# A change to a kernel

A Trainium2 kernel in Tile for eight cores. Each change is traced through the code before it is run; then its result is given, and at the end why.

## The inputs

From the reference program:

~~~python
D_MODEL = 1024
BATCH = 1
SEQ = 1024
DEPTH = 1
CTX_LEN = 256
GRID_W = 64
HEAD_DIM = 64
GQA_HEADS = 8
GQA_KV_HEADS = 2
GQA_GROUP = GQA_HEADS // GQA_KV_HEADS
DIFF_HEADS = 4
DIFF_V_DIM = 2 * HEAD_DIM
MIX_WIDTH = GQA_HEADS * HEAD_DIM + DIFF_HEADS * DIFF_V_DIM
A_Q_COLS = GQA_HEADS * HEAD_DIM
A_KV_COLS = GQA_KV_HEADS * HEAD_DIM
B_QK_COLS = DIFF_HEADS * 2 * HEAD_DIM
B_V_COLS = DIFF_HEADS * DIFF_V_DIM
QKV_COLS = A_Q_COLS + 2 * A_KV_COLS + 2 * B_QK_COLS + B_V_COLS
Q_BLOCK = 128
ROPE_THETA = 10000.0
N_EXPERTS = 32
TOP_K = 4
D_FF = D_MODEL
SWIGLU_ALPHA = 1.702
SWIGLU_LIMIT = 7.0
EXPERT_BLOCK = 128
N_MOD = 6
EPS = 1e-6
kernel_name = 'hybrid_gqa_diffattn_moe_dit_layer'
_drawn_inputs = setup_float32
def setup_float32(seed: int = 0) -> dict:
    key = jax.random.key(0)
    ks = jax.random.split(key, 21)
    f32 = jnp.float32
    nrm = lambda k, shape, s: jax.random.normal(k, shape, f32) * s
    return {
        'x': nrm(ks[0], (BATCH, SEQ, D_MODEL), 1.0),
        'c': nrm(ks[1], (BATCH, D_MODEL), 1.0),
        'ctx': nrm(ks[2], (BATCH, CTX_LEN, D_MODEL), 1.0),
        'c_ctx': nrm(ks[3], (D_MODEL,), 1.0),
        'w_ada': nrm(ks[4], (DEPTH, D_MODEL, N_MOD * D_MODEL), 0.5 * D_MODEL ** -0.5),
        'b_ada': nrm(ks[5], (DEPTH, N_MOD * D_MODEL), 0.02),
        'g_attn': 1.0 + nrm(ks[6], (DEPTH, D_MODEL), 0.05),
        'w_qkv': nrm(ks[7], (DEPTH, D_MODEL, QKV_COLS), D_MODEL ** -0.5),
        'gqa_q_norm': 1.0 + nrm(ks[8], (DEPTH, HEAD_DIM), 0.05),
        'gqa_k_norm': 1.0 + nrm(ks[9], (DEPTH, HEAD_DIM), 0.05),
        'diff_lambda': nrm(ks[10], (DEPTH, 4, HEAD_DIM), 0.1),
        'diff_subln': 1.0 + nrm(ks[11], (DEPTH, DIFF_V_DIM), 0.05),
        'w_o': nrm(ks[12], (DEPTH, MIX_WIDTH, D_MODEL), MIX_WIDTH ** -0.5),
        'g_ffn': 1.0 + nrm(ks[13], (DEPTH, D_MODEL), 0.05),
        'w_router': nrm(ks[14], (DEPTH, D_MODEL, N_EXPERTS), D_MODEL ** -0.5),
        'b_router': nrm(ks[15], (DEPTH, N_EXPERTS), 0.01),
        'w_in': nrm(ks[16], (DEPTH, N_EXPERTS, D_MODEL, 2 * D_FF), D_MODEL ** -0.5),
        'b_in': nrm(ks[17], (DEPTH, N_EXPERTS, 2 * D_FF), 0.02),
        'w_out': nrm(ks[18], (DEPTH, N_EXPERTS, D_FF, D_MODEL), D_FF ** -0.5),
        'b_out': nrm(ks[19], (DEPTH, N_EXPERTS, D_MODEL), 0.02),
        'g_final': 1.0 + nrm(ks[20], (D_MODEL,), 0.05),
    }
def setup_float32(seed=0):
    import zlib
    import numpy as np
    out = dict(_drawn_inputs(seed))
    spreads = {}
    factors = {'g_attn': 5.981,
     'gqa_q_norm': 8.0,
     'gqa_k_norm': 8.0,
     'diff_lambda': 3.655,
     'diff_subln': 3.831,
     'b_router': 21.079,
     'b_in': 23.407,
     'b_out': 29.661,
     'g_ffn': 3.292}
    for name, (base, spread) in spreads.items():
        noise = np.random.default_rng([zlib.crc32(name.encode()), seed]).standard_normal(out[name].shape)
        drawn = base * np.exp(spread * noise) if base else spread * noise
        out[name] = __import__('jax').numpy.asarray(drawn.astype(out[name].dtype))
    for name, factor in factors.items():
        out[name] = (out[name] * factor).astype(out[name].dtype)
    return out
def setup_inputs():
    return {k: jnp.asarray(v).astype(jnp.bfloat16) for k, v in setup_float32(0).items()}
~~~

## The kernel

This version passes the check below. Parts that the changes do not touch are left out, as marked.

~~~python
import math
import numpy as np
import concourse.bass as bass
from concourse import mybir
from concourse.engine_type import EngineType
F32 = mybir.dt.float32
BF = mybir.dt.bfloat16
FR = mybir.dt.float32r
F16 = mybir.dt.float16
U32 = mybir.dt.uint32
I32 = mybir.dt.int32
ALU = mybir.AluOpType
AF = mybir.ActivationFunctionType
AX = mybir.AxisListType
GROUPS = [list(range(8))]
EPS = 1e-6
TL = 64
CAP = 128 + TL
def input_shard_spec():
    ex = ("core_a", "core_b", "hbm")
    return {
        "w_in": (None, ex, None, None),
        "b_in": (None, ex, None),
        "w_out": (None, ex, None, None),
        "b_out": (None, ex, None),
    }
def _tables():
    rows = 1024 // 64
    row = np.repeat(np.arange(rows, dtype=np.float32), 64)
    col = np.tile(np.arange(64, dtype=np.float32), rows)
    inv = 10000.0 ** (-np.arange(16, dtype=np.float32) / 16)
    ang = np.stack([row[:, None] * inv, col[:, None] * inv], axis=1).astype(np.float32)
    cos, sin = np.cos(ang), np.sin(ang)
    c = np.stack([cos, cos], axis=2).reshape(1024, 64)
    s = np.stack([-sin, sin], axis=2).reshape(1024, 64)
    f = lambda a: a.reshape(8, 128, 64).transpose(1, 0, 2).reshape(128, 512)
    return np.concatenate([f(c), f(s)], axis=1).astype(np.float32)
def _consts():
    p = np.arange(128, dtype=np.float32)[:, None]
    j = np.tile(np.arange(8, dtype=np.float32)[None, :], (128, 1))
    one = np.ones_like(p)
    h, t = p // 64, p % 64
    return np.concatenate(
        [
            np.eye(128, dtype=np.float32),
            np.tile(np.arange(1, CAP + 1, dtype=np.float32)[None, :], (128, 1)),
# ... lines 47 to 57 left out
        ],
        axis=1,
    ).astype(np.float32)
def kernel(tc, ins, outs):
    nc = tc.nc
    V, A, P, T, S = nc.vector, nc.scalar, nc.gpsimd, nc.tensor, nc.sync
# ... lines 64 to 70 left out
    NCST = 128 + CAP + 128 + 17 + 6 + 6
    modrow_d = nc.dram_tensor("modrow", [32, 128], F32)
    h2_d = nc.dram_tensor("h2all", [1024, 1024], BF)
    y_d = nc.dram_tensor("ypart", [1280, 1024], BF)
    with tc.sbuf_pool(name="arena", bufs=1) as ar, tc.sbuf_pool(name="sm", bufs=1) as sm, tc.sbuf_pool(
        name="wk", bufs=2
    ) as wk:
        def at(name, shape, dt, off):
            return ar.tile(shape, dt, name=name, tag=name, offset=off)
        x_sb = at("x_sb", [128, 10, 1024], BF, 0)
        xT = at("xT", [128, 8, 1280], FR, 20480)
        wx = at("wx", [128, 8, 448], FR, 61440)
# ... lines 83 to 85 left out
        TC = at("TC", [128, 8, 2, 64], F32, 113152)
        TS = at("TS", [128, 8, 2, 64], F32, 117248)
        wa1 = at("wa1", [128, 8, 256], BF, 127488)
        wa2 = at("wa2", [128, 8, 512], BF, 131584)
        qk = at("qk", [128, 10, 4, 64], FR, 143872)
        qT = [at(f"qT{c}", [128, 1024], FR, 154272 + 4096 * c) for c in range(2)]
        kT = [at(f"kT{c}", [128, 1280], FR, 162464 + 5120 * c) for c in range(2)]
        vec = sm.tile([18, 128], BF, name="vec")
        vec2 = sm.tile([76, 128], BF, name="vec2")
        gq = sm.tile([128, 2, 64], BF, name="gq")
        idf = sm.tile([128, 128], F32, name="idf")
        xo = sm.tile([128, 1024], BF, name="xo")
        tabs = at("tabs", [128, 2, 8, 64], F32, 139776)
        cst = sm.tile([128, NCST - 128], F32, name="cst")
        dl = sm.tile([128, 4, 64], BF, name="dl")
        subg = sm.tile([128, 128], BF, name="subg")
        brt = sm.tile([128, 32], BF, name="brt")
        wrt = sm.tile([128, 8, 32], BF, name="wrt")
        idb = sm.tile([128, 128], BF, name="idb")
        idr = sm.tile([128, 128], FR, name="idr")
        idh = sm.tile([128, 128], F16, name="idh")
        trih = sm.tile([128, 128], F16, name="trih")
        onesh = sm.tile([128, 128], F16, name="onesh")
        half = sm.tile([128, 32], F32, name="half")
        zt = at("zt", [128, 1024], BF, 121344)
        warm = sm.tile([128, 1], F32, name="warm")
# ... lines 112 to 116 left out
        vcol = sm.tile([128, 76], F32, name="vcol")
        vc = sm.tile([128, 18], F32, name="vc")
        va = sm.tile([128, 10, 65], F16, name="va")
        vb = sm.tile([128, 10, 129], F16, name="vb")
        lam = sm.tile([128, 1], F32, name="lam")
        ss = sm.tile([128, 10], F32, name="ss")
        rs = sm.tile([128, 10], F32, name="rs")
        mods = sm.tile([128, 8, 5], F32, name="mods")
        m2r = sm.tile([4, 128], F32, name="m2r")
        av = sm.tile([128, 2, 8], F32, name="av")
        shh = sm.tile([128, 2, 8], F16, name="shh")
        bx = at("bx", [128, 448], F32, 123392)
        bc = at("bc", [128, 384], F32, 125184)
        s2 = sm.tile([128, 10, 2], F32, name="s2")
        r2 = sm.tile([128, 10, 2], F32, name="r2")
        mxp = sm.tile([128, 2, 8, 2], F32, name="mxp")
        mxb = sm.tile([128, 16 + 128], BF, name="mxb")
        m1x = sm.tile([128, 5], F32, name="m1x")
        def rsqrt(dst, src, n, scale):
            tmp = wk.tile([128, n], F32, name="rsq", tag=f"rsq{n}")
            V.tensor_scalar(tmp[:], src, scale, EPS, op0=ALU.mult, op1=ALU.add)
            return P.tensor_tensor(dst, tmp[:], half[:, 0:n], ALU.pow)
        pid = S.partition_id()
        kv = pid // 4
        dh = pid // 2
        wo = at("wo", [128, 8, 1024], BF, 20480)
        rowb = at("rowb", [128, 4, 1024], F32, 36864)
        boutb = at("boutb", [128, 4, 1024], BF, 53248)
        x1 = at("x1", [128, 1024], F32, 61440)
        gff = at("gff", [128, 1024], BF, 65536)
        gfi = at("gfi", [128, 1024], BF, 67584)
        chunks = {}
        def wsrc(e, kind, h):
            if kind < 2:
                return w_in[e, :, kind * 1024 + h * 512 : kind * 1024 + h * 512 + 512].rearrange("(k p) c -> p k c", p=128)
            return w_out[e, h * 512 : h * 512 + 512, :].rearrange("(k p) c -> p k c", p=128)
        def wshape(kind):
            return [128, 8, 512] if kind < 2 else [128, 4, 1024]
        wlist = [(e, kind, h) for e in range(4) for kind, h in ((0, 0), (1, 0), (0, 1), (1, 1), (2, 0), (2, 1))]
        def load_weights(i0, i1):
            for i in range(i0, i1):
                e, kind, h = wlist[i]
                chunks[wlist[i]] = at(f"wc{i}", wshape(kind), BF, 69632 + 8192 * (i % 10))
                S.dma_start(out=chunks[wlist[i]][:], in_=wsrc(e, kind, h))
        def pool_late(*fs):
            with tc.issue_after(last_pool[0].ins):
                for f in fs:
                    f()
        last_pool = [None]
        ORDER = {EngineType.PE, EngineType.Activation, EngineType.DVE, EngineType.SP}
        with tc.manual_schedule(engines=ORDER):
# ... lines 168 to 174 left out
            S.dma_start(out=xo[:], in_=x_in[bass.ds(pid * 128, 128), :])
            A.dma_start(out=x_sb[:, 0:2, :], in_=ctx_in.rearrange("(t p) d -> p t d", p=128))
            wqv = w_qkv.rearrange("(k p) c -> p k c", p=128)
            def wq_load(lo, w, src):
                return S.dma_start(out=wq[:, :, lo : lo + w], in_=wqv[:, :, bass.ds(src, w)])
# ... lines 180 to 182 left out
            wq_load(256, 64, kv * 64 + 640)
            wq_load(320, 128, dh * 128 + 1792)
            V.memset(warm[:], 0.0)
            V.memset(s2[:], 1.0)
            A.activation(warm[:], warm[:], AF.Exp)
            P.memset(half[:], -0.5)
            P.memset(onesh[:], 1.0)
            P.memset(zt[:], 0.0)
            for c in range(2):
                V.memset(qT[c][64:128, :].bitcast(F32), 0.0)
                P.memset(kT[c][64:128, :].bitcast(F32), 1.0)
            V.tensor_copy(idb[:], idf[:])
            V.tensor_copy(idr[:], idf[:])
            psa = tc.psum_pool(name="psa", bufs=1, reuse_waits="tile")
            pp = psa.__enter__()
            banks = dict(tp=(0, 1), mm=(2, 7), qkv=(3, 4), tq=(5, 6), sp=(0, 2), st=(4, 5, 6), s3=(4, 5, 6, 0, 1), th=(7,), pe=(2, 3, 0, 1), fl=(5,), a=(7,), b=(0, 1), h=(2, 3), c=(4,))
            turn = {}
            def pt_(name, shape, dt, tag):
                k = turn[tag] = turn.get(tag, -1) + 1
                bk = banks[tag]
                return pp.tile(shape, dt, name=f"{name}_{tag}{k}", tag=f"{name}_{tag}{k}", offset=2048 * bk[k % len(bk)])
            vps = pt_("vps", [128, 18], BF, "tp")
            T.transpose(vps[:], vec[:], idb[0:18, 0:18])
            V.tensor_copy(vc[:], vps[:])
            e1 = sm.tile([128, 16], F32, name="e1")
            A.activation(e1[:], vc[:, 0:16], AF.Exp, scale=-1.0)
            V.tensor_scalar(e1[:], e1[:], 1.0, None, op0=ALU.add)
            V.reciprocal(e1[:], e1[:])
            sf = sm.tile([128, 2, 8], F32, name="sf")
            V.tensor_tensor(sf[:].rearrange("p v k -> p (v k)"), vc[:, 0:16], e1[:], ALU.mult)
            sc4 = sm.tile([128, 8, 4], BF, name="sc4")
# ... lines 214 to 216 left out
            )
            mp = pt_("mp", [128, 2, 4], F32, "mm")
            for i in range(2):
                for k in range(8):
                    T.matmul(mp[:, i, :], wa1[:, k, i * 128 : i * 128 + 128], sc4[:, k, :], start=k == 0, stop=k == 7)
            m1s = sm.tile([128, 2, 4], F32, name="m1s")
# ... lines 223 to 232 left out
            tc.add_manual_dep(
# ... lines 234 to 239 left out
            for i in range(4):
                S.dma_start(
                    out=x_sb[:, 2 + 2 * i : 4 + 2 * i, :],
                    in_=x_in[256 * i : 256 * i + 256, :].rearrange("(t p) d -> p t d", p=128),
                )
# ... lines 245 to 253 left out
            S.dma_start(out=brt[:], in_=ins["b_router"][0].partition_broadcast(128))
            S.dma_start(out=wrt[:], in_=ins["w_router"][0].rearrange("(k p) c -> p k c", p=128))
            S.dma_start(
                out=y_d[:, :].rearrange("(a p) d -> p a d", p=128), in_=zt[:].unsqueeze(1).to_broadcast([128, 10, 1024])
            )
            P.memset(va[:, :, 64:65], 1.0)
            P.memset(vb[:, :, 128:129], 1.0)
            P.memset(mxb[:], 0.0)
            P.tensor_copy(idh[:], idf[:])
            def xpose(t):
                tp = pt_("tp", [128, 8, 128], BF, "tp")
                for k in range(8):
                    T.transpose(tp[:, k, :], x_sb[:, t, k * 128 : k * 128 + 128], idb[:])
                (V.tensor_copy if t in (1, 4, 8) else A.copy)(xT[:, :, t * 128 : t * 128 + 128], tp[:])
            for t in range(2):
                xpose(t)
            for t in range(2):
                A.activation(scr[:], x_sb[:, t, :], AF.Square, accum_out=ss[:, t : t + 1])
            gps = pt_("gps", [128, 8], BF, "tp")
            T.transpose(gps[:], vec2[0:8, :], idb[0:8, 0:8])
            V.tensor_copy(vcol[:, 0:8], gps[:])
            md = sm.tile([128, 16, 2], F32, name="md")
# ... lines 276 to 281 left out
            def bias(v, bt, c0):
                bp = pt_("bp", [128, 448], F32, "mm")
                for k in range(8):
                    T.matmul(
                        bp[:, 0 : 448 - c0],
                        shh[:, v, k : k + 1].to_broadcast([128, 128]),
                        wq[:, k, c0:448],
                        start=k == 0,
                        stop=k == 7,
                    )
                V.tensor_copy(bt[:], bp[:, 0 : 448 - c0]) if v else A.copy(bt[:], bp[:, 0 : 448 - c0])
            bias(1, bc, 64)
            for k in range(8):
                if k % 3 != 2:
                    A.mul(wcx[:, k, :], wq[:, k, 64:448], av[:, 1, k : k + 1])
                else:
                    V.tensor_scalar(wcx[:, k, :], wq[:, k, 64:448], av[:, 1, k : k + 1], None, op0=ALU.mult)
            bias(0, bx, 0)
            for k in range(8):
                if k < 2:
                    wxi = P.tensor_scalar(wx[:, k, :], wq[:, k, :], av[:, 0, k : k + 1], None, op0=ALU.mult)
                elif k < 5:
                    V.tensor_scalar(wx[:, k, :], wq[:, k, :], av[:, 0, k : k + 1], None, op0=ALU.mult)
                else:
                    A.mul(wx[:, k, :], wq[:, k, :], av[:, 0, k : k + 1])
            with tc.issue_after(wxi.ins):
# ... lines 308 to 321 left out
            ev = [0]
            def heads_t(t0, t1, chs, tag="tq"):
                n = t1 - t0
                for ch in chs:
                    tq = pt_("tq", [128, 512], F32, tag)
                    for j in range(n):
                        T.matmul(tq[0:64, j * 128 : j * 128 + 128], qk[:, t0 + j, ch, :], idr[:], start=True, stop=True)
                    off = (t0 if ch % 2 else t0 - 2) * 128
                    dst = (kT if ch % 2 else qT)[ch // 2]
                    A.copy(dst[0:64, off : off + n * 128], tq[0:64, 0 : n * 128])
            def rope(t0, half_, tab_c, tab_s, mid=None):
                c0 = 128 * half_
                t1_ = at(f"ropa{t0}{half_}", [128, 4, 128], F32, 12288 if half_ else (0, 12288)[t0 // 6])
                t2_ = at(f"ropb{t0}{half_}", [128, 4, 128], F32, 14336 if half_ else (2048, 14336)[t0 // 6])
                rr = rows[:, t0 : t0 + 4, c0 : c0 + 128]
                last_pool[0] = P.tensor_tensor(
# ... lines 338 to 342 left out
                if half_:
# ... lines 344 to 346 left out
                    for h in range(2):
                        for c in range(2):
                            V.tensor_tensor(o5[:, :, c, :, h, :], r5[:, :, c, :, 1 - h, :], s5[:, :, :, h, :], ALU.mult)
                else:
                    r5 = rr.rearrange("p t (b h f) -> p t b h f", h=2, f=16)
                    o5 = t2_[:].rearrange("p t (b h f) -> p t b h f", h=2, f=16)
# ... lines 353 to 363 left out
            jk = sm.tile([128, 64], F32, name="jk")
            def project(t):
                c0 = 64 if t < 2 else 0
                w = wcx if t < 2 else wx
                ps = pt_("ps", [128, 448], F32, "qkv")
                for k in range(8):
                    T.matmul(ps[:, 0 : 448 - c0], xT[:, k, t * 128 : t * 128 + 128], w[:, k, :], start=k == 0, stop=k == 7)
                V.scalar_tensor_tensor(
                    rows[:, t, c0:448],
                    ps[:, 0 : 448 - c0],
                    rs[:, t : t + 1],
                    (bc if t < 2 else bx)[:],
                    op0=ALU.mult,
                    op1=ALU.add,
                )
                for c in range(1 if t < 2 else 0, 2):
                    A.activation(jk[:], rv[:, t, c, :], AF.Square, accum_out=s2[:, t, c : c + 1])
            def norms(t0, t1):
                rsqrt(
                    r2[:, t0:t1].rearrange("p a b -> p (a b)"),
                    s2[:, t0:t1].rearrange("p a b -> p (a b)"),
                    2 * (t1 - t0),
                    1.0 / 64,
                )
            def rope_b(t0):
                u = t0 - 2
                rope(t0, 1, tabs[:, 0, u : u + 4].unsqueeze(2).to_broadcast([128, 4, 2, 64]), tabs[:, 1, u : u + 4])
            def rope_a(t0, mid=None):
                u = t0 - 2
                nv = rv[:, t0 : t0 + 4, 0:2, :]
                V.tensor_tensor(nv, nv, r2[:, t0 : t0 + 4].unsqueeze(3).to_broadcast([128, 4, 2, 64]), ALU.mult)
                rope(t0, 0, TC[:, u : u + 4], TS[:, u : u + 4], mid)
            def values(t0, t1):
                P.tensor_copy(va[:, t0:t1, 0:64], rv[:, t0:t1, 4, :])
                A.copy(vb[:, t0:t1, 0:128], rows[:, t0:t1, 320:448])
# ... lines 399 to 416 left out
            project(4)
            vps2f = pt_("vps2f", [128, 68], F32, "mm")
            T.matmul(vps2f[:], vec2[:], idb[0:76, 8:76], start=True, stop=True)
            V.tensor_copy(vcol[:, 8:76], vps2f[:])
            mp2 = pt_("mp2", [128, 4, 2], F32, "mm")
            for i in range(4):
                for k in range(8):
                    T.matmul(mp2[:, i, :], wa2[:, k, i * 128 : i * 128 + 128], sc4[:, k, 0:4:2], start=k == 0, stop=k == 7)
            m2s = sm.tile([128, 4, 2], F32, name="m2s")
            V.tensor_copy(m2s[:], mp2[:])
            m2 = sm.tile([128, 4], F32, name="m2")
# ... lines 428 to 432 left out
            norms(2, 6)
            m2p = pt_("m2p", [4, 128], F32, "mm")
            T.transpose(m2p[:], m2[:], idf[:])
            V.tensor_copy(m2r[:], m2p[:])
# ... lines 437 to 441 left out
            xpose(9)
            project(6)
            values(2, 6)
            project(7)
            heads_t(2, 6, (3, 2))
            rope_a(2)
            project(8)
            project(9)
            heads_t(2, 6, (1, 0))
            send = [sm.tile([128, 8, w], F16, name=f"send{w}") for w in (64, 128)]
            recv = [sm.tile([128, 8, w], F16, name=f"recv{w}") for w in (64, 128)]
            order = [(1, 0), (1, 1), (0, 0), (0, 1)]
            pts = [at(f"pt{n}", [128, 10, 512], F16, 10240 * (n % 2)) for n in range(4)]
            def row_max(s, j):
                c, h = order[s]
                i = 4 * h + 2 * (j // 3)
                sp = pt_("sp", [128, 1024], F32, "sp")
                if j % 3 < 2:
                    q = i + j % 3
                    for n in range(2):
                        T.matmul(
                            sp[:, n * 512 : n * 512 + 512],
                            qT[c][:, q * 128 : q * 128 + 128],
                            kT[c][:, n * 512 : n * 512 + 512],
                            start=True,
                            stop=True,
                        )
                    V.tensor_reduce(mxp[:, c, q, 0:1], sp[:], axis=AX.X, op=ALU.max)
                else:
                    for n in range(2):
                        T.matmul(
                            sp[:, n * 256 : n * 256 + 256],
                            qT[c][:, (i + n) * 128 : (i + n) * 128 + 128],
                            kT[c][:, 1024:1280],
                            start=True,
                            stop=True,
                        )
                    V.tensor_reduce(
                        mxp[:, c, i : i + 2, 1],
                        sp[:, 0:512].rearrange("p (n f) -> p n f", n=2),
                        axis=AX.X,
                        op=ALU.max,
                    )
            def set_max(s):
                c, h = order[s]
                j = c * 8 + 4 * h
                V.tensor_tensor(
                    mxb[:, 64 + j : 68 + j], mxp[:, c, 4 * h : 4 * h + 4, 0], mxp[:, c, 4 * h : 4 * h + 4, 1], ALU.max
                )
            def use_max(s):
                c, h = order[s]
                j = c * 8 + 4 * h
                rp = pt_("rp", [128, 512], F32, "st")
                for n in range(4):
                    T.matmul(rp[:, n * 128 : n * 128 + 128], mxb[:, j + n : j + n + 128], idb[:], start=True, stop=True)
                A.mul(qT[c][64:65, h * 512 : h * 512 + 512], rp[64:65, :], -1.0)
            def weigh(s, kt):
                c, h = order[s]
                st = pt_("st", [128, 512], F32, "s3" if s == 3 else "st")
                T.matmul(
                    st[:], kT[c][:, kt * 128 : kt * 128 + 128], qT[c][:, h * 512 : h * 512 + 512], start=True, stop=True
                )
                A.activation(pts[s][:, kt, :], st[:], AF.Exp, scale=0.125)
            late = []
            pos = []
            def mix_v(s, i):
                c, h = order[s]
                v, dv = ((va, 64), (vb, 128))[c]
                po = pt_("po", [128, 129], F32, "pe")[:] if s == 3 else pot[:, (4 * s + i) % 3, :]
                for kt in range(10):
                    T.matmul(
                        po[:, 0 : dv + 1], pts[s][:, kt, i * 128 : i * 128 + 128], v[:, kt, :], start=kt == 0, stop=kt == 9
                    )
                rec = wk.tile([128, 1], F32, name="rec", tag="rec")
                V.reciprocal(rec[:], po[:, dv : dv + 1])
                if s == 3 and i % 2:
                    A.mul(send[c][:, 4 * h + i, :], po[:, 0:dv], rec[:])
                elif s >= 2:
                    V.tensor_scalar(send[c][:, 4 * h + i, :], po[:, 0:dv], rec[:], None, op0=ALU.mult)
                else:
                    late.append((send[c][:, 4 * h + i, :], po[:, 0:dv], rec[:]))
            def scale_out():
                while late:
                    A.mul(*late.pop(0))
            def exchange(c, between=lambda: None):
                with tc.collective(replica_groups=GROUPS, shared_outs=[recv[c][:]], sems=1) as cc:
                    inc = cc.remote_dma_broadcast_einops(
                        recv[c][:], send[c][:], remote_sem=cc.sems[0], rearrange="R p S f -> S p R f"
                    )
                    between()
                    cc.wait_inc(cc.sems[0], inc, acquire=[recv[c][:]])
# ... lines 533 to 536 left out
            s4 = sm.tile([128, 4], F32, name="s4")
            r4 = sm.tile([128, 4], F32, name="r4")
            A2 = rowb[:, 2, :]
            wrf = sm.tile([128, 8, 32], FR, name="wrf")
            def diff_stats():
                V.scalar_tensor_tensor(dd[:], recv[1][:, 1:8:2, :], lam[:], recv[1][:, 0:8:2, :], op0=ALU.mult, op1=ALU.add)
                V.tensor_tensor(sqd[:], dd[:], dd[:], ALU.mult)
                V.tensor_reduce(s4[:], sqd[:], axis=AX.X, op=ALU.add)
                rsqrt(r4[:], s4[:], 4, 1.0 / 128)
            def diff_mix():
                V.tensor_scalar(r4[:], r4[:], 1.0 - lam_init, None, op0=ALU.mult)
                for hh in range(4):
                    V.scalar_tensor_tensor(
                        mix[:, 512 + hh * 128 : 640 + hh * 128],
                        dd[:, hh, :],
                        r4[:, hh : hh + 1],
                        subg[:],
                        op0=ALU.mult,
                        op1=ALU.mult,
                    )
            pieces = [(s, j) for s in range(4) for j in range(6)]
            def more_max(n):
                for _ in range(n):
                    if pieces:
                        row_max(*pieces.pop(0))
            rope_b(6)
            norms(6, 10)
            heads_t(6, 10, (3, 2))
            values(6, 10)
            S.dma_start(out=wo[:], in_=ins["w_o"][0].rearrange("(k p) c -> p k c", p=128))
            S.dma_start(
                out=rowb[:].rearrange("p a b -> p (a b)"),
                in_=modrow_d[:, :].flatten().partition_broadcast(128),
            )
            S.dma_start(out=gff[:], in_=ins["g_ffn"][0].partition_broadcast(128))
            S.dma_start(out=gfi[:], in_=ins["g_final"][:].partition_broadcast(128))
            S.dma_start(out=boutb[:], in_=b_out.partition_broadcast(128))
            load_weights(0, 10)
            more_max(6)
            set_max(0)
            rope_a(6, lambda: more_max(1))
            use_max(0)
            lp = sm.tile([128, 2, 64], F32, name="lp")
            ls = sm.tile([128, 2], F32, name="ls")
            lam_init = 0.8 - 0.6 * math.exp(0.0)
            for s in range(4):
                for kt in range(10):
                    weigh(s, kt)
                    if s < 3 and kt in (0, 1, 3, 4, 5):
                        more_max(1)
                    if s < 3 and kt == 5:
                        set_max(s + 1)
                    if s < 3 and kt == 7:
                        use_max(s + 1)
                    if s < 2 and kt == 9:
                        more_max(1)
                    if s == 0 and kt == 3:
                        heads_t(6, 10, (1, 0), "th")
                        pot = pt_("pot", [128, 3, 129], F32, "th")
                    if kt in (3, 5, 7, 9):
                        scale_out()
                    if s > 0 and kt in (2, 4, 6, 8):
                        mix_v(s - 1, kt // 2 - 1)
                    if s == 1 and kt == 6:
                        V.tensor_tensor(lp[:], dl[:, 0:4:2, :], dl[:, 1:4:2, :], ALU.mult)
                        V.tensor_reduce(ls[:], lp[:], axis=AX.X, op=ALU.add)
                        A.activation(ls[:], ls[:], AF.Exp)
                        V.tensor_tensor(lam[:], ls[:, 1:2], ls[:, 0:1], ALU.subtract)
                        V.tensor_scalar(lam[:], lam[:], -lam_init, None, op0=ALU.add)
                    if (s, kt) == (3, 7):
                        diff_stats()
                if s == 2:
                    exchange(1)
                    V.scalar_tensor_tensor(A2, A2, 1.0, gff[:], op0=ALU.add, op1=ALU.mult)
                    pool_late(lambda: P.tensor_copy(wrf[:], wrt[:]))
            for i in range(4):
                mix_v(3, i)
            exchange(0)
            diff_mix()
            fl = pt_("fl", [128, 512], F32, "fl")
            for _ in range(8):
                T.matmul(fl[:], idb[:], boutb[:, 0, 0:512], start=True, stop=True)
            gtok = sm.tile([128, 8, 4], F32, name="gtok")
            h2 = at("h2", [128, 1024], FR, 154272)
            h2b = [at(f"h2b{n}", [128, 512], BF, 162464 + 1024 * n) for n in range(2)]
            h2T = at("h2T", [128, 8, 128], FR, 158368)
            pws = [pt_(f"pw{n}", [128, 512], F32, "b") for n in range(2)]
            def project_out(kk):
                mt = pt_("mt", [128, 4, 128], F16, "a")
                for k in range(4):
                    kx = 4 * kk + k
                    T.transpose(mt[:, k, :], mix[:, kx * 128 : kx * 128 + 128], idh[:])
                V.tensor_copy(mixT[:, 4 * kk : 4 * kk + 4], mt[:])
                for n in range(2):
                    for k in range(4 * kk, 4 * kk + 4):
                        T.matmul(
                            pws[n][:], mixT[:, k, :], wo[:, k, n * 512 : n * 512 + 512], start=k == 4, stop=k == 3
                        )
# ... lines 635 to 637 left out
            s1 = sm.tile([128, 2], F32, name="s1")
            r1 = sm.tile([128, 1], F32, name="r1")
            sqx = at("sqx", [128, 1024], F32, 2048)
            xa = at("xa", [128, 1024], F32, 6144)
            for n in range(2):
# ... lines 643 to 645 left out
                A.activation(sqx[:, sl], x1[:, sl], AF.Square, accum_out=s1[:, n : n + 1])
            V.tensor_tensor(xa[:, 0:512], x1[:, 0:512], A2[:, 0:512], ALU.mult)
            V.tensor_tensor(s1[:, 0:1], s1[:, 0:1], s1[:, 1:2], ALU.add)
            rsqrt(r1[:], s1[:, 0:1], 1, 1.0 / 1024)
            V.tensor_tensor(xa[:, 512:1024], x1[:, 512:1024], A2[:, 512:1024], ALU.mult)
            lg = pt_("lg", [128, 32], F32, "c")
            for n in range(2):
                sl = slice(n * 512, n * 512 + 512)
                V.scalar_tensor_tensor(h2[:, sl], xa[:, sl], r1[:], rowb[:, 1, sl], op0=ALU.mult, op1=ALU.add)
                A.copy(h2b[n][:], h2[:, sl].bitcast(F32))
            for n in range(2):
                ht = pt_("ht", [128, 4, 128], F32, "h")
                for k in range(4):
                    kx = 4 * n + k
                    T.matmul(ht[:, k, :], h2[:, kx * 128 : kx * 128 + 128], idr[:], start=True, stop=True)
                V.tensor_copy(h2T[:, 4 * n : 4 * n + 4], ht[:])
            for k in range(8):
                T.matmul(lg[:], h2T[:, k, :], wrf[:, k, :], start=k == 0, stop=k == 7)
            with tc.collective(replica_groups=GROUPS, shared_outs=[h2_d[:, :], gtok[:]], sems=2) as cc:
                def send_h(n):
                    return cc.remote_dma_broadcast_einops(
                        h2_d[:, 512 * n : 512 * n + 512], h2b[n][:], remote_sem=cc.sems[0], repeat="R p f -> S (R p) f"
                    )
                h_in = [send_h(0)]
                lgs = sm.tile([128, 32], F32, name="lgs")
                V.tensor_tensor(lgs[:], lg[:], brt[:], ALU.add)
                m8 = sm.tile([128, 8], F32, name="m8")
                V.max(m8[:], lgs[:])
                ngm = sm.tile([128, 1], F32, name="ngm")
                V.tensor_scalar(ngm[:], m8[:, 0:1], -1.0, None, op0=ALU.mult)
                ex = sm.tile([128, 32], F32, name="ex")
                A.activation(ex[:], lgs[:], AF.Exp, bias=ngm[:])
                gsum = sm.tile([128, 1], F32, name="gsum")
# ... lines 679 to 681 left out
                gates_in = cc.remote_dma_broadcast_einops(
                    gtok[:], ex[:], remote_sem=cc.sems[1], rearrange="R p (S e) -> S p R e", sizes=dict(e=4)
                )
                h_in.append(send_h(1))
# ... lines 686 to 688 left out
            bl1 = sm.tile([128, 32], F32, name="bl1")
# ... lines 690 to 696 left out
            ptok = sm.tile([128, 8, 4], F32, name="ptok")
            ptok2 = sm.tile([128, 8, 4], F32, name="ptok2")
            mskh = sm.tile([128, 9, 4], F16, name="mskh")
            P.memset(mskh[:, 8, :], 0.0)
            meta = sm.tile([128, 8, 4, 4], F16, name="meta")
            iota_h = sm.tile([128, CAP + TL], F16, name="iota_h")
            nrf = sm.tile([128, 1], F32, name="nrf")
            nri = sm.tile([128, 1], I32, name="nri")
            cnt = sm.tile([128, 4], F32, name="cnt")
            cmp6 = sm.tile([128, 6], F32, name="cmp6")
            pool_late(
                lambda: P.tensor_copy(iota_h[:, 0:CAP], iota1),
                lambda: P.tensor_copy(iota_h[:, CAP : CAP + TL], iota1[:, 128:CAP]),
                lambda: P.tensor_copy(trih[:], cst[:, CAP : CAP + 128]),
                lambda: P.tensor_copy(meta[:, :, :, 0], pcol.unsqueeze(2).to_broadcast([128, 8, 4])),
                lambda: P.tensor_copy(meta[:, :, :, 1], jcol.unsqueeze(2).to_broadcast([128, 8, 4])),
                lambda: P.tensor_copy(meta[:, :, :, 3], rcol.unsqueeze(2).to_broadcast([128, 8, 4])),
            )
            psm = tc.psum_pool(name="psm", bufs=1, reuse_waits="tile")
            pp = psm.__enter__()
            mbanks = dict(hp=(0, 1, 2), yp=(3, 4), tx=(5, 6), mp=(7, 3))
            mturn = {}
            def pm_(name, shape, dt, tag):
                k = mturn[tag] = mturn.get(tag, -1) + 1
                bk = mbanks[tag]
                return pp.tile(shape, dt, name=f"{name}m{k}", tag=f"{name}m{k}", offset=2048 * bk[k % len(bk)])
            V.tensor_scalar(mskh[:, 0:8, :], gtok[:], 0.0, None, op0=ALU.is_gt)
            V.tensor_copy(meta[:, :, :, 2], gtok[:])
            cp = pm_("cp", [128, 9, 4], F32, "mp")
            T.matmul(cp[:], trih[:], mskh[:], start=True, stop=False)
            for j in range(8):
                T.matmul(
# ... lines 729 to 738 left out
            def ew(name, shape, dt, off):
                uid[0] += 1
                return at(f"{name}_{uid[0]}", shape, dt, off)
            def slots(e, pt, base):
                sh = ew("S", [128, 8, CAP + TL], F16, base)
                for j in range(8):
                    V.tensor_scalar(sh[:, j, :], iota_h[:], pt[:, j, e : e + 1], None, op0=ALU.is_equal)
                return sh
            def small(name, e, shape, dt):
                if mode[0] == "m":
                    return sm.tile(shape, dt, name=f"{name}{e}")
                return wk.tile(shape, dt, name=name, tag="x" + name)
            def entries(e, sh):
# ... lines 752 to 758 left out
                if m < 128:
                    V.memset(ms[:, 1], 0.0)
                    V.tensor_copy(ms[:, 0], mpp[:, 0])
                    V.tensor_copy(ms[0:m, 1], mpp[0:m, 1])
                else:
                    V.tensor_copy(ms[:], mpp[:])
                gi = small("gi", e, [128, 2], F32)
                V.tensor_tensor(gi[:], ms[:, :, 0], ms[:, :, 1], ALU.add)
                ig = small("ig", e, [128, 2], U32)
                V.tensor_scalar(ig[:], gi[:], -1.0, 0.0, op0=ALU.add, op1=ALU.max)
                return ms, ig
            def fetch(ig, base):
                xg = []
                for b, n in ((0, 128), (1, TL)):
                    xg.append(ew("xg", [128, 1024], BF, base + 4096 + 2048 * b))
                    P.indirect_dma_start(
                        out=xg[b][0:n, :],
                        out_offset=None,
                        in_=h2_d[:, :],
                        in_offset=bass.IndirectOffsetOnAxis(ap=ig[0:n, b : b + 1], axis=0),
                    )
                return xg
            def targets(e, ms):
                un = small("un", e, [128, 2], F32)
                V.scalar_tensor_tensor(un[:], ms[:, :, 0], 0.0, spare, op0=ALU.is_equal, op1=ALU.mult)
                rw = small("rw", e, [128, 2], F32)
                V.tensor_tensor(rw[:], ms[:, :, 3], mulc, ALU.mult)
                V.tensor_tensor(rw[:], rw[:], un[:], ALU.add)
                isx = small("isx", e, [128, 2], U32)
                V.tensor_tensor(isx[:], rw[:], hadd, ALU.add)
                hg = small("hg", e, [128, 2], F32)
                V.tensor_scalar(hg[:], ms[:, :, 2], 0.5, None, op0=ALU.mult)
                return isx, hg
            def columns(xg, base):
                xgT = ew("xgT", [128, 8, CAP], BF, base + 8192)
                for kk in range(2):
                    tpx = pm_("tpx", [128, 4, CAP], BF, "tx")
                    for b, n in ((0, 128), (1, TL)):
                        for k in range(4):
                            kx = kk * 4 + k
                            T.transpose(
                                tpx[:, k, 128 * b : 128 * b + n], xg[b][0:n, kx * 128 : kx * 128 + 128], idb[0:n, 0:n]
                            )
                    (A.copy if kk else V.tensor_copy)(xgT[:, kk * 4 : kk * 4 + 4, :], tpx[:])
                return xgT
            def hidden(e, f, getw, xgT, act):
# ... lines 805 to 810 left out
                xgl = wk.tile([128, CAP], F32, name="xgl")
# ... lines 812 to 814 left out
                th = wk.tile([128, CAP], F32, name="th")
                A.activation(th[:], xgl[:], AF.Tanh, scale=0.851)
                xl = wk.tile([128, CAP], F32, name="xl")
                V.tensor_scalar(xl[:], hp[:, 1, :], bl1[:, e * 8 + f : e * 8 + f + 1], 8.0, op0=ALU.add, op1=ALU.min)
                tt = wk.tile([128, CAP], F32, name="tt")
                V.scalar_tensor_tensor(tt[:], th[:], 1.0, xgl[:], op0=ALU.add, op1=ALU.mult)
                V.scalar_tensor_tensor(act[:, f, :], xl[:], -6.0, tt[:], op0=ALU.max, op1=ALU.mult)
            def scatter(view, idx, src):
                P.indirect_dma_start(
                    out=view,
                    out_offset=bass.IndirectOffsetOnAxis(ap=idx, axis=0),
                    in_=src,
                    in_offset=None,
                    compute_op=ALU.add,
                )
            def gated_bias(e, ms):
                bg = ew("bg", [128, 1024], BF, 14336)
                A.mul(bg[:], boutb[:, e, :], ms[:, 0, 2:3])
                bt = ew("bt", [128, 512], BF, 16384)
                for n in range(2):
                    q = slice(n * TL, n * TL + TL)
                    A.mul(bt[q, :], boutb[q, e, n * 512 : n * 512 + 512], ms[q, 1, 2:3])
                return bg, bt
            def out_main(e, getw, act, tg, gb):
                isx, hg = tg
                yb = ew("yb", [128, 1024], BF, 18432)
                for n in range(2):
                    sl = slice(n * 512, n * 512 + 512)
                    yp = pm_("yp", [128, 512], F32, "yp")
                    for f in range(8):
                        T.matmul(yp[:], act[:, f, 0:128], getw(2, f // 4)[:, f % 4, sl], start=f == 0, stop=f == 7)
                    V.scalar_tensor_tensor(yb[:, sl], yp[:], hg[:, 0:1], gb[0][:, sl], op0=ALU.mult, op1=ALU.add)
                scatter(y_d[:, :], isx[:, 0:1], yb[:])
# ... lines 848 to 864 left out
            x1c = [sm.tile([128, 512], F32, name=f"x1c{c}") for c in range(2)]
            gt2c = sm.tile([128, 512], F32, name="gt2c")
            gfc = sm.tile([128, 512], BF, name="gfc")
            pair = sm.tile([128, 128], F32, name="pair")
            for h in range(2):
                q, sl = slice(64 * h, 64 * h + 64), slice(512 * h, 512 * h + 512)
                pool_late(
                    lambda: P.tensor_copy(gt2c[q, :], rowb[q, 3, sl]),
                    lambda: P.tensor_copy(gfc[q, :], gfi[q, sl]),
                    lambda: P.tensor_tensor(pair[:, 64 * h : 64 * h + 64], idf[:, 0:64], idf[:, 64:128], ALU.add),
                )
            lists = {}
            xgs = {}
            def plan(e):
                lists[e] = entries(e, slots(e, ptok, 21504 + 4096 * e))
# ... lines 880 to 886 left out
            for e in range(4):
                base = 154272 if e % 2 else 0
                nb = 0 if e % 2 else 154272
                def getw(kind, h):
                    return chunks[e, kind, h]
                act = ew("act", [128, 8, CAP], BF, base + 11264)
                for f in range(8):
                    hidden(e, f, getw, xgT, act)
                    if e == 0 and f == 0:
                        plan(3)
                        tgs = [targets(i, lists[i][0]) for i in range(4)]
                    if f == 1 and e in (1, 2):
                        xgs[e + 1] = fetch(lists[e + 1][1], nb)
                    if f == 3 and e == 1:
                        V.tensor_reduce(nrf[:], cnt[:], axis=AX.X, op=ALU.max)
                        V.tensor_scalar(cmp6[:], capr, nrf[:], None, op0=ALU.is_lt)
                        V.tensor_reduce(nrf[:], cmp6[:], axis=AX.X, op=ALU.add)
                        V.tensor_copy(nri[:], nrf[:])
                    if f == 4:
                        gb = gated_bias(e, lists[e][0])
                    if f == 6 and e == 0:
                        for c in range(2):
                            for h in range(2):
# ... lines 910 to 913 left out
                if e == 3:
                    out_tail(e, getw, act, tgs[e], gb)
                    out_main(e, getw, act, tgs[e], gb)
                else:
                    xgT = columns(xgs[e + 1], nb)
                    out_main(e, getw, act, tgs[e], gb)
# ... lines 920 to 928 left out
                        def getw(kind, h):
                            if (kind, h) not in cur:
                                if (kind, h) != (1, h) and kind < 2 or (kind, h) == (2, 0):
                                    cur.clear()
                                w = ew("wf", wshape(kind), BF, 21504 + 8192 * (kind % 2 if kind < 2 else h))
                                S.dma_start(out=w[:], in_=wsrc(e, kind, h))
                                cur[kind, h] = w
                            return cur[kind, h]
# ... lines 937 to 955 left out
            s9 = sm.tile([128, 2], F32, name="s9")
            r9 = sm.tile([128, 2], F32, name="r9")
# ... lines 958 to 977 left out
            for c in range(2):
                yf = pp.tile([128, 512], F32, name="yf", tag="yf")
# ... lines 980 to 986 left out
                sp = pp.tile([128, 1], F32, name="sp9", tag="sp9")
# ... lines 988 to 1004 left out
~~~

## The check

Each version is built for the chip and then run in the instruction-level simulator with its race detector on. The run must end, and the outputs must be finite and agree with the reference within bounds. A version can fail by a data race, a semaphore race, a deadlock, NaN or inf, wrong values, a read of memory that it has not written, or a refusal by the build. The simulator fills memory that was never written with NaN and refuses most reads of bytes that still belong to an earlier tile. Tile gives a tile its slot at its first write; tiles of one tag take their slots in the order in which the code first writes them, while other ready work may be reordered; a deadlock over slots is found when the kernel is built.

## Change 1, to the kernel above

~~~diff
--- before.py
+++ after.py
@@ -129,7 +129,7 @@
         bc = at("bc", [128, 384], F32, 125184)
         s2 = sm.tile([128, 10, 2], F32, name="s2")
         r2 = sm.tile([128, 10, 2], F32, name="r2")
-        mxp = sm.tile([128, 2, 8, 2], F32, name="mxp")
+        mxp = sm.tile([128, 2, 8, 3], F32, name="mxp")
         mxb = sm.tile([128, 16 + 128], BF, name="mxb")
         m1x = sm.tile([128, 5], F32, name="m1x")
         def rsqrt(dst, src, n, scale):
@@ -195,7 +195,7 @@
             V.tensor_copy(idr[:], idf[:])
             psa = tc.psum_pool(name="psa", bufs=1, reuse_waits="tile")
             pp = psa.__enter__()
-            banks = dict(tp=(0, 1), mm=(2, 7), qkv=(3, 4), tq=(5, 6), sp=(0, 2), st=(4, 5, 6), s3=(4, 5, 6, 0, 1), th=(7,), pe=(2, 3, 0, 1), fl=(5,), a=(7,), b=(0, 1), h=(2, 3), c=(4,))
+            banks = dict(tp=(0, 1), mm=(2, 7), qkv=(3, 4), tq=(5, 6), sp=(0, 1, 2), st=(3, 4, 5), s3=(3, 4, 5, 0, 1), th=(6, 7), po=(6, 7), pe=(2, 3, 4, 6), fl=(7,), a=(7,), b=(0, 1), h=(2, 3), c=(4,))
             turn = {}
             def pt_(name, shape, dt, tag):
                 k = turn[tag] = turn.get(tag, -1) + 1
@@ -454,19 +454,18 @@
             pts = [at(f"pt{n}", [128, 10, 512], F16, 10240 * (n % 2)) for n in range(4)]
             def row_max(s, j):
                 c, h = order[s]
-                i = 4 * h + 2 * (j // 3)
-                sp = pt_("sp", [128, 1024], F32, "sp")
-                if j % 3 < 2:
-                    q = i + j % 3
-                    for n in range(2):
-                        T.matmul(
-                            sp[:, n * 512 : n * 512 + 512],
-                            qT[c][:, q * 128 : q * 128 + 128],
-                            kT[c][:, n * 512 : n * 512 + 512],
-                            start=True,
-                            stop=True,
-                        )
-                    V.tensor_reduce(mxp[:, c, q, 0:1], sp[:], axis=AX.X, op=ALU.max)
+                i = 4 * h + 2 * (j // 5)
+                sp = pt_("sp", [128, 512], F32, "sp")
+                if j % 5 < 4:
+                    q, n = i + j % 5 // 2, j % 2 if j < 5 else (j - 5) % 2
+                    T.matmul(
+                        sp[:],
+                        qT[c][:, q * 128 : q * 128 + 128],
+                        kT[c][:, n * 512 : n * 512 + 512],
+                        start=True,
+                        stop=True,
+                    )
+                    V.tensor_reduce(mxp[:, c, q, n : n + 1], sp[:], axis=AX.X, op=ALU.max)
                 else:
                     for n in range(2):
                         T.matmul(
@@ -477,17 +476,15 @@
                             stop=True,
                         )
                     V.tensor_reduce(
-                        mxp[:, c, i : i + 2, 1],
-                        sp[:, 0:512].rearrange("p (n f) -> p n f", n=2),
+                        mxp[:, c, i : i + 2, 2],
+                        sp[:].rearrange("p (n f) -> p n f", n=2),
                         axis=AX.X,
                         op=ALU.max,
                     )
             def set_max(s):
                 c, h = order[s]
                 j = c * 8 + 4 * h
-                V.tensor_tensor(
-                    mxb[:, 64 + j : 68 + j], mxp[:, c, 4 * h : 4 * h + 4, 0], mxp[:, c, 4 * h : 4 * h + 4, 1], ALU.max
-                )
+                V.tensor_reduce(mxb[:, 64 + j : 68 + j], mxp[:, c, 4 * h : 4 * h + 4, :], axis=AX.X, op=ALU.max)
             def use_max(s):
                 c, h = order[s]
                 j = c * 8 + 4 * h
@@ -507,7 +504,7 @@
             def mix_v(s, i):
                 c, h = order[s]
                 v, dv = ((va, 64), (vb, 128))[c]
-                po = pt_("po", [128, 129], F32, "pe")[:] if s == 3 else pot[:, (4 * s + i) % 3, :]
+                po = pt_("po", [128, 129], F32, "pe" if s == 3 else "po")
                 for kt in range(10):
                     T.matmul(
                         po[:, 0 : dv + 1], pts[s][:, kt, i * 128 : i * 128 + 128], v[:, kt, :], start=kt == 0, stop=kt == 9
@@ -554,7 +551,7 @@
                         op0=ALU.mult,
                         op1=ALU.mult,
                     )
-            pieces = [(s, j) for s in range(4) for j in range(6)]
+            pieces = [(s, j) for s in range(4) for j in range(10)]
             def more_max(n):
                 for _ in range(n):
                     if pieces:
@@ -572,9 +569,15 @@
             S.dma_start(out=gfi[:], in_=ins["g_final"][:].partition_broadcast(128))
             S.dma_start(out=boutb[:], in_=b_out.partition_broadcast(128))
             load_weights(0, 10)
-            more_max(6)
+            keep = pt_("keep", [128, 512], F32, "fl")
+            def keep_warm(n):
+                for _ in range(n):
+                    T.matmul(keep[:], idb[:], x_sb[:, 9, 0:512], start=True, stop=True)
+            for n in range(10):
+                more_max(1)
+                keep_warm(1 + n % 2)
             set_max(0)
-            rope_a(6, lambda: more_max(1))
+            rope_a(6, lambda: more_max(2))
             use_max(0)
             lp = sm.tile([128, 2, 64], F32, name="lp")
             ls = sm.tile([128, 2], F32, name="ls")
@@ -582,33 +585,38 @@
             for s in range(4):
                 for kt in range(10):
                     weigh(s, kt)
-                    if s < 3 and kt in (0, 1, 3, 4, 5):
-                        more_max(1)
+                    if s < 3:
+                        more_max((1, 2, 1, 1, 1, 2, 0, 0, 0, 0)[kt])
                     if s < 3 and kt == 5:
                         set_max(s + 1)
                     if s < 3 and kt == 7:
                         use_max(s + 1)
-                    if s < 2 and kt == 9:
+                    if s < 2 and kt >= 8:
                         more_max(1)
                     if s == 0 and kt == 3:
                         heads_t(6, 10, (1, 0), "th")
-                        pot = pt_("pot", [128, 3, 129], F32, "th")
-                    if kt in (3, 5, 7, 9):
+                    if kt in ((2, 3, 4, 5) if s == 2 else (3, 5, 7, 9)):
                         scale_out()
-                    if s > 0 and kt in (2, 4, 6, 8):
+                    if s in (1, 3) and kt in (2, 4, 6, 8):
                         mix_v(s - 1, kt // 2 - 1)
+                    if s == 2 and kt in (1, 2, 3, 4):
+                        mix_v(1, kt - 1)
+                    if s == 2 and kt == 6:
+                        exchange(1)
+                        pool_late(lambda: P.tensor_copy(wrf[:], wrt[:]))
+                    if s == 0 and kt == 9:
+                        pool_late(
+                            lambda: P.tensor_scalar(A2, A2, 1.0, 1.0, op0=ALU.add, op1=ALU.mult),
+                            lambda: P.tensor_tensor(A2, A2, gff[:], ALU.mult),
+                        )
                     if s == 1 and kt == 6:
                         V.tensor_tensor(lp[:], dl[:, 0:4:2, :], dl[:, 1:4:2, :], ALU.mult)
                         V.tensor_reduce(ls[:], lp[:], axis=AX.X, op=ALU.add)
                         A.activation(ls[:], ls[:], AF.Exp)
                         V.tensor_tensor(lam[:], ls[:, 1:2], ls[:, 0:1], ALU.subtract)
                         V.tensor_scalar(lam[:], lam[:], -lam_init, None, op0=ALU.add)
-                    if (s, kt) == (3, 7):
+                    if (s, kt) == (3, 5):
                         diff_stats()
-                if s == 2:
-                    exchange(1)
-                    V.scalar_tensor_tensor(A2, A2, 1.0, gff[:], op0=ALU.add, op1=ALU.mult)
-                    pool_late(lambda: P.tensor_copy(wrf[:], wrt[:]))
             for i in range(4):
                 mix_v(3, i)
             exchange(0)
~~~

### Trace

1. The hunks in order.
 - `mxp` grows from `[128, 2, 8, 2]` to `[128, 2, 8, 3]`, 64 bytes more per partition.
 - `banks`: `sp` becomes (0,1,2), `st` (3,4,5), `s3` (3,4,5,0,1), `th` (6,7), new `po` (6,7), `pe` (2,3,4,6), `fl` (7,).
 - `row_max` works on one-bank tiles `[128, 512]`, ten pieces per `s`.
 - `set_max` becomes one `tensor_reduce` into bf16 `mxb`.
 - `mix_v` takes a `po` tile per call instead of slices of `pot`.
 - `pieces` has 40 entries.
 - New `keep` tile in PSUM and `keep_warm`, reading `x_sb[:, 9, 0:512]`. `more_max` counts change.
 - In the loop: new `scale_out`/`mix_v` times, `exchange(1)` at (2,6), `A2` work on GpSimd at (0,9), `diff_stats` at (3,5).

2. Piece indices. For j=0..3, `i + j % 5 // 2` gives q = i, i, i+1, i+1 and n = 0,1,0,1. j=4 takes the else branch and writes `mxp[:, c, i : i + 2, 2]`. For j=5..8, i rises by 2 and n = (j-5)%2 = 0,1,0,1. j=9 is the else branch again. All 4×3 entries per (c, h) are written before `set_max` reads them.

3. Piece counts. Ten go before `set_max(0)`. The old numbers need the callback of `rope_a` once (1+5=6), so it now yields 2. Through kt=5 come 1+2+1+1+1+2=8, total 10 before `set_max(1)`. kt 8 and 9 yield 2 for the next `s`, then 8 more; the same holds at s=1 into s=2. The s=2 pieces start at (0,8), after `heads_t(6, 10, (1, 0), "th")` at (0,3). Row 64 of `qT` stays zero until `use_max(s)`, after all ten pieces of that `s`. The counts agree.

4. Is the `set_max` output legal? It reduces [128,4,3] over X to [128,4] in SBUF bf16 with max. Max selects a value, so only the same final bf16 rounding as the old `tensor_tensor` occurs. The Trainium skill does not say what a builder check makes of it; nothing is accumulated.

5. Banks. `sp` of 512 fp32 is 2048 bytes, exactly one bank. `sp` 0-2, `st` 3-5 and `po` 6-7 are disjoint. `keep` is in bank 7, as `mm` partly was; the `mm` tiles were read before it in code order. The heads tiles use banks 6 and 7 at (0,3), after the last `keep` matmul.

6. Can `late` hold too many `po` tiles for two banks? At s=1: mix at kt 2 (bank 6), scaled at kt 3; mix at kt 4 (bank 7), scaled at kt 5; kt 6 and 8 likewise, the last scaled at kt 9. At s=2: mix at 1, then `scale_out` precedes `mix_v` at 2, 3, 4, and kt 5 scales the last. One tile is pending at a time. At s=3 the evacuations are on VectorE directly. No slot cycle here.

7. `exchange(1)` at (2,6) sends `send[1]`, filled from s=0 and s=1, whose last `A.mul` is issued at (2,5). `diff_stats` at (3,5) reads `recv[1]` after that exchange and `lam` from (1,6). The places of `dd` and `sqd` are left out. Late banks: `pe` uses 2,3,4,6, whose earlier `s3` and `po` tiles are consumed by instructions earlier in code; `fl` and `a` share bank 7 in PE order.

8. `A2` on GpSimd: both operations have SBUF operands, `rowb` fp32 and `gff` bf16, so no PSUM rule is touched. (A2+1)·1·gff equals the old formula. `exchange(1)` no longer precedes it, and nothing reads `A2` before `xa`.

9. `keep_warm`: `T.matmul(keep[:], idb[:], x_sb[:, 9, 0:512], ...)`. Both operands are bf16 and the output is one bank of fp32. Who owns these bytes? `x_sb` lies at arena offset 0, 10×2048 = 20480 bytes; slice 9 is 18432..19456 and was written by the `x_in` load. But the last printed PE use was `xpose(9)`; the new reads come after `rope_a(2)` and `rope_b(6)`.

10. Rope tiles in the same arena: `ropa20` at offset 0, `ropb20` at 2048, `ropa61` at 12288, `ropb61` at 14336, 2048 bytes each. They do not touch 18432..19456, so slice 9 itself is not overwritten. They do lie inside the range of the tile `x_sb`. When does a rope tile get its slot? At its first write, once the tiles holding that range are released, and a tile's release depends on all of its accessors.

11. Does a later read in code really hold the old tile? Yes: `load_weights(0, 10)` writes `wc5` at 110592..118784, over `TC` (113152..117248), before `rope_a(6, ...)` reads `TC[:, u : u + 4]`. That code works only if the write waits for accesses that follow it in the code. There `wc5` sits on the SP queue, which that `rope_a` does not need, so no cycle forms.

12. The same rule at `rope_a(2)`. The write of `t2_` (`ropb20`, offset 2048; `o5` views it) needs `x_sb` released. That now needs the last `keep_warm` matmul. `ORDER` holds PE to code order, and before `keep_warm` PE has `heads_t(2, 6, (1, 0))`, which reads `qk` chunks 0 and 1. Those are the half-0 rotated columns (`c0 = 128 * half_`) produced by this `rope_a(2)`. The first `more_max(1)` also reads `kT[1]`, which needs `rope_b(6)` with its tile at 12288. So rope waits for `x_sb`, `x_sb` for `keep_warm`, `keep_warm` for heads, heads for rope. Some lines of `rope` are left out, but the `t2_` view and the `qk` readers are printed.

13. Before the change the last printed reader was `xpose(9)`, which itself needs only `x_sb`, the identity and banks 0/1 and stands on PE ahead of the heads of tiles 2 to 5, so the release came without rope.

14. Weighing. The index work, banks and `po` rotation close. The one fault found is the extended life of `x_sb`; it does not depend on schedule, since PE order is fixed. The doubt is whether release is taken by the bytes actually read rather than by the tile, in which case slice 9 would be untouched and the version would pass. A release per tile makes a cycle of slots, to be found at build: a deadlock is forecast.

Verdict before the run: it deadlocks (chance of passing: 27 in 100).

### Result

The version deadlocked.

~~~text
concourse.bass_interp.DeadlockException: Deadlock detected!
Tile wo_157 (needed by I-683, InstDMACopy from kernel.py::563) is waiting for a slot of tag 'wo' (without tag= or offset=, a tile's tag is its name) of pool 'arena' (bufs=1); live tiles on the bytes of that tag's free slots: xT_104.
Tile ropa21_534 (needed by I-536, InstTensorTensor from kernel.py::337) is waiting for a slot of tag 'ropa21' (without tag= or offset=, a tile's tag is its name) of pool 'arena' (bufs=1); live tiles on the bytes of that tag's free slots: x_sb_103.
Tile ropb21_535 (needed by I-537, InstTensorTensor from kernel.py::349) is waiting for a slot of tag 'ropb21' (without tag= or offset=, a tile's tag is its name) of pool 'arena' (bufs=1); live tiles on the bytes of that tag's free slots: x_sb_103.
If tiles on the same bytes must be live at the same time, give one of them other bytes, for example with offset= or a larger ring window.
Core 0, ins I-538, InstTensorTensor from kernel.py::349 deadlocked waiting for instruction I-537, InstTensorTensor from kernel.py::349 to start in instruction I-538
Core 0, ins I-539, InstTensorTensor from kernel.py::349 deadlocked waiting for instruction I-538, InstTensorTensor from kernel.py::349 to start in instruction I-539
Core 0, ins I-541, InstTensorTensor from kernel.py::358 deadlocked waiting for instruction I-536, InstTensorTensor from kernel.py::337 to complete in instruction I-541
Core 0, ins I-541, InstTensorTensor from kernel.py::358 deadlocked waiting for instruction I-538, InstTensorTensor from kernel.py::349 to complete in instruction I-541
Core 0, ins I-541, InstTensorTensor from kernel.py::358 deadlocked waiting for instruction I-540, InstTensorTensor from kernel.py::349 to complete in instruction I-541
Core 0, ins I-543, InstTensorScalarPtr from kernel.py::137 deadlocked waiting for instruction I-541, InstTensorTensor from kernel.py::358 to start in instruction I-543
Core 0, ins I-544, InstTensorTensor from kernels/kernel
~~~

## Trying a fix

Steps 9 to 12 found it: `keep_warm` holds x_sb_103. The message names ropa21_534 (I-536) and ropb21_535 (I-537), so the circle already closes at `rope_b(2)`, through `heads_t(2, 6, (3, 2))`; wo_157 waits behind it for xT_104. The moving operand needs bytes outside the arena: `xo`.

~~~diff
--- before.py
+++ after.py
@@ -573,5 +573,5 @@
             def keep_warm(n):
                 for _ in range(n):
-                    T.matmul(keep[:], idb[:], x_sb[:, 9, 0:512], start=True, stop=True)
+                    T.matmul(keep[:], idb[:], xo[:, 0:512], start=True, stop=True)
             for n in range(10):
                 more_max(1)
~~~

`xo` is bf16, 1024 columns wide, loaded at the start and held in pool `sm` with its own bytes, so `x_sb` is released without the 15 warming matmuls and the rope tiles get their slots. No space is added. The banks, the 40 pieces and the `po` turns were recounted and close. The doubt lies in what the deadlock hid: the left-out places of `dd` and `sqd`, and the earlier `exchange(1)`. Chance of passing: 87 in 100.

The patched version passed the check.

The patched version, not run on a chip, passed. The run confirms that reading `xo` cures the fault; `keep_warm` stays in the change. That the circle closes at `rope_b(2)` rests on a left-out call. "The moving operand needs bytes outside the arena" is too strong: arena bytes would also do, as long as nothing that PE must finish ahead of a `keep_warm` matmul needs a write that waits for those bytes. `exchange(1)` and the new banks passed together, not proven singly.

## Why change 1 failed

The deciding rule comes from the message: a tile holds all its bytes while it is live, so reading only bytes 18432 to 19455 of `x_sb` does not free those at 12288. Before the change the last printed reader was `xpose(9)`, which stands on PE ahead of the heads of tiles 2 to 5, so the overlay could be freed first.

On a chip. The build stops while the instructions are being ordered, so no program exists and nothing reaches a chip.

The trace in hindsight. Step 12 decided it, but it closes the ring at `rope_a(2)`. The message shows it closing earlier, at the `half_` 1 tiles of token tiles 2 to 5, which step 10's list omits; that call is not printed.

One sentence of step 12 is false: "The first `more_max(1)` also reads `kT[1]`, which needs `rope_b(6)`". Piece (0, 0) reads `kT[1]` columns 0 to 511, while `heads_t(6, 10, (3, 2))` fills columns 768 to 1279. Only the place behind those heads on PE ties its matmul to `rope_b(6)`.

Step 9 gives 18432..19456 as slice 9; those are only the bytes of its first half, which is read, and the whole slice runs to 20479. Nothing later turns on it.

Step 12 leans on left-out lines of `rope`. The result settles step 14's doubt: the whole tile stays live. The pass of the patched version bears out steps 2, 3, 5 and 6 on the pieces, the banks and the `po` turns.

To carry over. When a change adds a late read of a tile whose bytes later tiles reuse, check every later tile first written on any of its bytes, and whether the new reader stands, by its engine's fixed order or by what it reads, behind work that needs that write.
